# Evacuating the transposed layer-norm tiles from PSUM and splitting them into high and low parts for the next matmuls

A Trainium2 kernel in raw Bass, reviewed for correctness before it was run.

## The reference

~~~python
import jax, jax.numpy as jnp
from jax import lax
import numpy as np
D_MODEL = 1024
BATCH = 1
SEQ = 256
DEPTH = 2
DEC_BATCH = 8
DEC_SEQ = 8
PAST_LEN = 2048
PAGE_SIZE = 128
N_MEM = 256
D_A = 512
K_A = 31
D_B = 1024
K_B = 4
H_B = 8
BW_B = D_B // H_B
LRU_C = 8.0
D_C = 512
H_C = 4
DH_C = D_C // H_C
N_BRANCH = 3
D_IN = 2 * D_A + 2 * D_B + D_C + N_BRANCH * D_MODEL
SPLITS = (2 * D_A, 2 * D_A + D_B, 2 * D_A + 2 * D_B, 2 * D_A + 2 * D_B + D_C)
D_FF = 2816
N_EXPERTS = 8
TOP_K = 2
D_FF_E = 2816
N_DENSE = (DEPTH + 1) // 2
N_MOE = DEPTH // 2
ALPHA = (2.0 * DEPTH) ** 0.25
BETA = (8.0 * DEPTH) ** -0.25
LN_EPS = 1e-5
kernel_name = 'hybrid_conv_rglru_memxattn_decoder_step'
def layer_norm(x, g, b):
    xf = x.astype(jnp.float32)
    mu = jnp.mean(xf, axis=-1, keepdims=True)
    var = jnp.mean(jnp.square(xf - mu), axis=-1, keepdims=True)
    y = (xf - mu) * lax.rsqrt(var + LN_EPS) * g.astype(jnp.float32) + b.astype(jnp.float32)
    return y.astype(x.dtype)
def causal_depthwise_conv(x_full, w, b):
    c = x_full.shape[-1]
    y = lax.conv_general_dilated(x_full, w[:, None, :].astype(x_full.dtype), window_strides=(1,),
                                 padding='VALID', dimension_numbers=('NWC', 'WIO', 'NWC'),
                                 feature_group_count=c)
    return y + b
def rg_lru(x, h0, w_a, b_a, w_x, b_x, lam):
    bsz, t, _ = x.shape
    xh = x.reshape(bsz, t, H_B, BW_B)
    r = jax.nn.sigmoid(jnp.einsum('bthi,hij->bthj', xh, w_a).reshape(bsz, t, D_B) + b_a)
    i = jax.nn.sigmoid(jnp.einsum('bthi,hij->bthj', xh, w_x).reshape(bsz, t, D_B) + b_x)
    log_a = -LRU_C * r.astype(jnp.float32) * jax.nn.softplus(-lam.astype(jnp.float32))
    a = jnp.exp(log_a)
    u = jnp.sqrt(-jnp.expm1(2.0 * log_a)) * (i * x).astype(jnp.float32)
    u = u.at[:, 0].add(a[:, 0] * h0.astype(jnp.float32))
    def combine(left, right):
        return (left[0] * right[0], right[0] * left[1] + right[1])
    _, h = lax.associative_scan(combine, (a, u), axis=1)
    return h.astype(x.dtype), h[:, -1].astype(x.dtype)
def token_mixing(x, buf_a, buf_b, h0, mem_k, mem_v,
                 w_in, b_in, w_conv_a, b_conv_a, ln_a_g, ln_a_b, w_a_out,
                 w_conv_b, b_conv_b, w_rg_a, b_rg_a, w_rg_x, b_rg_x, lru_lambda, w_b_out,
                 w_c_out, w_mix_out):
    bsz, t, _ = x.shape
    z = x @ w_in + b_in
    z_a, z_b, z_g, q, z_m = jnp.split(z, SPLITS, axis=-1)
    u = z_a[..., :D_A] * jax.nn.sigmoid(z_a[..., D_A:])
    u_full = jnp.concatenate([buf_a, u], axis=1)
    c_a = causal_depthwise_conv(u_full, w_conv_a, b_conv_a)
    y_a = jax.nn.silu(layer_norm(c_a, ln_a_g, ln_a_b)) @ w_a_out
    xb_full = jnp.concatenate([buf_b, z_b], axis=1)
    c_b = causal_depthwise_conv(xb_full, w_conv_b, b_conv_b)
    h_seq, h_last = rg_lru(c_b, h0, w_rg_a, b_rg_a, w_rg_x, b_rg_x, lru_lambda)
    y_b = (h_seq * jax.nn.gelu(z_g)) @ w_b_out
    qh = q.reshape(bsz, t, H_C, DH_C)
    s = jnp.einsum('bthd,bmhd->bhtm', qh, mem_k, preferred_element_type=jnp.float32) * (DH_C ** -0.5)
    p = jax.nn.softmax(s, axis=-1)
    o = jnp.einsum('bhtm,bmhd->bthd', p.astype(x.dtype), mem_v).reshape(bsz, t, D_C)
    y_c = o @ w_c_out
    g = jax.nn.sigmoid(z_m).reshape(bsz, t, N_BRANCH, D_MODEL)
    merged = g[:, :, 0] * y_a + g[:, :, 1] * y_b + g[:, :, 2] * y_c
    return (merged @ w_mix_out, u_full[:, -(K_A - 1):], xb_full[:, -(K_B - 1):], h_last)
def swiglu(x, w_g, w_u, w_d):
    return (jax.nn.silu(x @ w_g) * (x @ w_u)) @ w_d
def moe_swiglu(x, w_router, b_router, w_gate, w_up, w_down):
    logits = (x @ w_router + b_router).astype(jnp.float32)
    top_v, top_i = lax.top_k(logits, TOP_K)
    probs = jax.nn.softmax(top_v, axis=-1)
    gates = jnp.sum(jax.nn.one_hot(top_i, N_EXPERTS, dtype=jnp.float32) * probs[..., None], axis=-2).astype(x.dtype)
    out = jnp.zeros_like(x)
    for e in range(N_EXPERTS):
        out = out + gates[..., e:e + 1] * swiglu(x, w_gate[e], w_up[e], w_down[e])
    return out
def setup_inputs(seed: int = 0) -> dict:
    key = jax.random.key(seed)
    ks = jax.random.split(key, 40)
    def nrm(k, shape, scale):
        return jax.random.normal(k, shape, jnp.float32) * scale
    u = jax.random.uniform(ks[20], (DEPTH, D_B), jnp.float32, minval=0.9, maxval=0.999)
    s = u ** (1.0 / LRU_C)
    lru_lambda = jnp.log(s) - jnp.log1p(-s)
    return {
        'x_prompt': nrm(ks[0], (BATCH, SEQ, D_MODEL), 1.0),
        'x_sample': nrm(ks[1], (DEC_BATCH, DEC_SEQ, D_MODEL), 1.0),
        'state_conv_a': nrm(ks[2], (DEPTH, DEC_BATCH, K_A - 1, D_A), 0.5),
        'state_conv_b': nrm(ks[3], (DEPTH, DEC_BATCH, K_B - 1, D_B), 1.0),
        'state_rglru': nrm(ks[4], (DEPTH, DEC_BATCH, D_B), 0.5),
        'cache_mem_k': nrm(ks[5], (DEPTH, DEC_BATCH, N_MEM, H_C, DH_C), 1.0),
        'cache_mem_v': nrm(ks[6], (DEPTH, DEC_BATCH, N_MEM, H_C, DH_C), 1.0),
        'mem_prompt': nrm(ks[7], (BATCH, N_MEM, D_MODEL), 1.0),
        'w_in': nrm(ks[8], (DEPTH, D_MODEL, D_IN), D_MODEL ** -0.5),
        'b_in': nrm(ks[9], (DEPTH, D_IN), 0.02),
        'w_conv_a': nrm(ks[10], (DEPTH, K_A, D_A), K_A ** -0.5),
        'b_conv_a': nrm(ks[11], (DEPTH, D_A), 0.02),
        'ln_a_g': 1.0 + nrm(ks[12], (DEPTH, D_A), 0.02),
        'ln_a_b': nrm(ks[13], (DEPTH, D_A), 0.02),
        'w_a_out': nrm(ks[14], (DEPTH, D_A, D_MODEL), D_A ** -0.5),
        'w_conv_b': nrm(ks[15], (DEPTH, K_B, D_B), K_B ** -0.5),
        'b_conv_b': nrm(ks[16], (DEPTH, D_B), 0.02),
        'w_rg_a': nrm(ks[17], (DEPTH, H_B, BW_B, BW_B), BW_B ** -0.5),
        'b_rg_a': nrm(ks[18], (DEPTH, D_B), 0.02),
        'w_rg_x': nrm(ks[19], (DEPTH, H_B, BW_B, BW_B), BW_B ** -0.5),
        'b_rg_x': nrm(ks[21], (DEPTH, D_B), 0.02),
        'lru_lambda': lru_lambda,
        'w_b_out': nrm(ks[22], (DEPTH, D_B, D_MODEL), D_B ** -0.5),
        'w_mem_kv': nrm(ks[23], (DEPTH, D_MODEL, 2 * D_C), D_MODEL ** -0.5),
        'w_c_out': nrm(ks[24], (DEPTH, D_C, D_MODEL), D_C ** -0.5),
        'w_mix_out': nrm(ks[25], (DEPTH, D_MODEL, D_MODEL), BETA * D_MODEL ** -0.5),
        'ln1_g': 1.0 + nrm(ks[26], (DEPTH, D_MODEL), 0.02),
        'ln1_b': nrm(ks[27], (DEPTH, D_MODEL), 0.02),
        'w_ff_gate': nrm(ks[28], (N_DENSE, D_MODEL, D_FF), D_MODEL ** -0.5),
        'w_ff_up': nrm(ks[29], (N_DENSE, D_MODEL, D_FF), D_MODEL ** -0.5),
        'w_ff_down': nrm(ks[30], (N_DENSE, D_FF, D_MODEL), BETA * D_FF ** -0.5),
        'w_router': nrm(ks[31], (N_MOE, D_MODEL, N_EXPERTS), D_MODEL ** -0.5),
        'b_router': nrm(ks[32], (N_MOE, N_EXPERTS), 0.01),
        'w_e_gate': nrm(ks[33], (N_MOE, N_EXPERTS, D_MODEL, D_FF_E), D_MODEL ** -0.5),
        'w_e_up': nrm(ks[34], (N_MOE, N_EXPERTS, D_MODEL, D_FF_E), D_MODEL ** -0.5),
        'w_e_down': nrm(ks[35], (N_MOE, N_EXPERTS, D_FF_E, D_MODEL), BETA * D_FF_E ** -0.5),
        'ln2_g': 1.0 + nrm(ks[36], (DEPTH, D_MODEL), 0.02),
        'ln2_b': nrm(ks[37], (DEPTH, D_MODEL), 0.02),
    }
def reference(x_prompt, x_sample, state_conv_a, state_conv_b, state_rglru, cache_mem_k, cache_mem_v,
              mem_prompt, w_in, b_in, w_conv_a, b_conv_a, ln_a_g, ln_a_b, w_a_out,
              w_conv_b, b_conv_b, w_rg_a, b_rg_a, w_rg_x, b_rg_x, lru_lambda, w_b_out,
              w_mem_kv, w_c_out, w_mix_out, ln1_g, ln1_b, w_ff_gate, w_ff_up, w_ff_down,
              w_router, b_router, w_e_gate, w_e_up, w_e_down, ln2_g, ln2_b):
    def run_layer(l, x, buf_a, buf_b, h0, mem_k, mem_v):
        mix, nb_a, nb_b, h_last = token_mixing(
            x, buf_a, buf_b, h0, mem_k, mem_v,
            w_in[l], b_in[l], w_conv_a[l], b_conv_a[l], ln_a_g[l], ln_a_b[l], w_a_out[l],
            w_conv_b[l], b_conv_b[l], w_rg_a[l], b_rg_a[l], w_rg_x[l], b_rg_x[l], lru_lambda[l], w_b_out[l],
            w_c_out[l], w_mix_out[l])
        x = layer_norm(ALPHA * x + mix, ln1_g[l], ln1_b[l])
        j = l // 2
        if l % 2 == 0:
            f = swiglu(x, w_ff_gate[j], w_ff_up[j], w_ff_down[j])
        else:
            f = moe_swiglu(x, w_router[j], b_router[j], w_e_gate[j], w_e_up[j], w_e_down[j])
        x = layer_norm(ALPHA * x + f, ln2_g[l], ln2_b[l])
        return x, nb_a, nb_b, h_last
    b_p = x_prompt.shape[0]
    n_mem = mem_prompt.shape[1]
    y_p = x_prompt
    y_s = x_sample
    p_conv_a, p_conv_b, p_h, p_mk, p_mv = [], [], [], [], []
    s_conv_a, s_conv_b, s_h = [], [], []
    for l in range(DEPTH):
        kv = mem_prompt @ w_mem_kv[l]
        mk = kv[..., :D_C].reshape(b_p, n_mem, H_C, DH_C)
        mv = kv[..., D_C:].reshape(b_p, n_mem, H_C, DH_C)
        zero_a = jnp.zeros((b_p, K_A - 1, D_A), x_prompt.dtype)
        zero_b = jnp.zeros((b_p, K_B - 1, D_B), x_prompt.dtype)
        zero_h = jnp.zeros((b_p, D_B), x_prompt.dtype)
        y_p, na, nb, nh = run_layer(l, y_p, zero_a, zero_b, zero_h, mk, mv)
        p_conv_a.append(na)
        p_conv_b.append(nb)
        p_h.append(nh)
        p_mk.append(mk)
        p_mv.append(mv)
        y_s, na, nb, nh = run_layer(l, y_s, state_conv_a[l], state_conv_b[l], state_rglru[l],
                                    cache_mem_k[l], cache_mem_v[l])
        s_conv_a.append(na)
        s_conv_b.append(nb)
        s_h.append(nh)
    return (y_p, y_s, jnp.stack(p_conv_a), jnp.stack(p_conv_b), jnp.stack(p_h), jnp.stack(p_mk), jnp.stack(p_mv),
            jnp.stack(s_conv_a), jnp.stack(s_conv_b), jnp.stack(s_h))
_drawn_inputs = setup_inputs
def setup_inputs(seed=0):
    import zlib
    import numpy as np
    out = dict(_drawn_inputs(seed))
    spreads = {}
    factors = {'b_conv_a': 3.523,
     'ln_a_g': 7.351,
     'ln_a_b': 5.709,
     'b_rg_a': 8.0,
     'b_rg_x': 7.439,
     'b_router': 6.237,
     'cache_mem_k': 3.426,
     'cache_mem_v': 2.96}
    for name, (base, spread) in spreads.items():
        noise = np.random.default_rng([zlib.crc32(name.encode()), seed]).standard_normal(out[name].shape)
        drawn = base * np.exp(spread * noise) if base else spread * noise
        out[name] = __import__('jax').numpy.asarray(drawn.astype(out[name].dtype))
    for name, factor in factors.items():
        out[name] = (out[name] * factor).astype(out[name].dtype)
    return out
~~~

## The kernel before

This version failed with a data race:

~~~text
PsumBankConflict: PSUM bank conflict (core 0): Activation READ(psum) and the earlier DVE READ(psum) both use PSUM bank 3, partitions 0-31, and nothing orders them: the earlier instruction is DVE instruction #504 and engine Activation is only synchronized with DVE instructions through #503. Two engines may not access one 2048-byte PSUM bank within the same 32-partition quadrant at the same time, reads included and whether or not their bytes overlap (here partitions 0-127 on DVE and 0-127 on Activation): the bank is one single-ported RAM per partition and the hardware does not arbitrate. On trn2 the NEFF runs to completion and NRT reports TRAINIUM_NC_ERROR_TYPE_PSUM_COLLISION (NRT_EXEC_COMPLETED_WITH_ERR, code 1004), a colliding read can return corrupted data and a colliding Activation or DVE write is mostly dropped; measured for every pairing of a PE write, an Activation read or write and a DVE read or write in one block, clean across quadrants and across banks. Order the two with a semaphore wait, or put them on different banks. (neuron-cc's scheduler fences such pairs, in a pass concourse does not run; Tile serializes the accesses to each PSUM bank.)
[cut]
~~~

Parts that the change does not touch are left out, as marked.

~~~python
from contextlib import ExitStack
import concourse.bass as bass
from concourse import mybir
F32 = mybir.dt.float32
F32R = mybir.dt.float32r
I32 = mybir.dt.int32
U32 = mybir.dt.uint32
ALU = mybir.AluOpType
ACT = mybir.ActivationFunctionType
AX = mybir.AxisListType
P = 128
DEPTH = 2
D = 1024
KT = D // P
SEQ, DEC, DSEQ = 256, 8, 8
NSAMP = DEC * DSEQ
T = SEQ + NSAMP
TOK = [0, 128, T - 128]
DUP = 64
N_MEM = 256
D_A, K_A = 512, 31
D_B, K_B = 1024, 4
D_C, H_C = 512, 4
JA, JB, JC = D_A // P, D_B // P, D_C // P
D_IN = 2 * D_A + 2 * D_B + D_C + 3 * D
D_FF = 2816
FT = D_FF // P
NE = 8
CAP = T // 2
SIZES = [P, CAP]
ALPHA = (2.0 * DEPTH) ** 0.25
EPS = 1e-5
QSCALE = float(P) ** -0.5
LN_STEPS = len(TOK)
HIST = 1 + JB + 2 + JA
SLOTS = 6
E_SLOTS = 11
SPLITS = 3
AHEAD = 2
UNIT = 1024
SBUF_FIRST, SBUF_END = 16512, 229344
BANKS = 8
TURN = (2, 0, 1)
MAX_TAPS, PROBS_TAP = {15: range(0, 4), 16: range(4, 8), 21: [8], 26: [9]}, 29
BRANCHES = [(2, "yc"), (0, "ya"), (1, "yb")]
Y_TILES = [(t, c, 256) for t in range(3) for c in range(0, D, 256)]
SEG_A = K_A - 1 + DSEQ
SEG_B = K_B - 1 + DSEQ
LEN_A = K_A - 1 + SEQ + DEC * SEG_A
LEN_B = K_B - 1 + SEQ + DEC * SEG_B
_c = 0
COL = {}
# ... lines 53 to 57 left out
NCOL = _c
ZA_U, ZA_G, ZB, ZG, ZQ, ZM = 0, JA, 2 * JA, 2 * JA + JB, 2 * JA + 2 * JB, 2 * JA + 2 * JB + JC
# ... lines 60 to 62 left out
class Plan:
# ... lines 64 to 77 left out
    def step(self, closes=(), unit=None, split=False):
        self.steps += 1
        for key in closes:
            if key not in self.tiles:
                self.tile(*key)
# ... lines 83 to 91 left out
def make_plan():
    p = Plan()
    for l in range(DEPTH):
# ... lines 95 to 102 left out
        for m in range(2):
            p.tile(l, "v", m)
# ... lines 105 to 108 left out
        for b in range(DEC):
            if b % 4 == 0:
                p.tile(l, "ss", b // 4)
# ... lines 112 to 117 left out
        for h in range(H_C):
            p.tile(l, "o", h)
        others = [(p.next_bank + n) % BANKS for n in range(4)]
        p.tile(l, "mean", 0, bank=others[0])
        p.step([(l, "mean", 0)])
        for n in range(KT):
            p.tile(l, "g", 2, n, bank=others[(n + 1) % 4])
        p.tile(l, "var", 0, bank=others[(KT + 1) % 4])
# ... lines 126 to 141 left out
        for n in range(6):
            p.tile(l, "mix", n)
# ... lines 144 to 147 left out
        if l % 2 == 0:
# ... lines 149 to 152 left out
            for n in range(6):
                p.tile(l, "down", n)
# ... lines 155 to 163 left out
    for f in range(0, FT, 2):
        for w in "gu":
            p.tile("e", w, f // 2)
# ... lines 167 to 173 left out
    for n in range(4):
        p.tile("e", "down", n)
# ... lines 176 to 189 left out
def trunk(nc, x0, x0T, chan, rows, hist, stream, router_w, router_b, experts,
# ... lines 191 to 194 left out
    with ExitStack() as ctx:
# ... lines 196 to 206 left out
        def sem(name):
            return ctx.enter_context(nc.semaphore(name))
        psum = ctx.enter_context(nc.psum_tensor("psum", [P, BANKS, 512], F32))
# ... lines 210 to 228 left out
        ARENA = 28248
# ... lines 230 to 232 left out
        def cut(n, a=None):
# ... lines 234 to 236 left out
            v = arena[:, at:at + n]
            return v.rearrange("p (a b) -> p a b", a=a) if a else v
        def cut_r(name, n, a):
            v = place(name, [P, a, n // a], arena_at + 4 * off[0], F32R)
# ... lines 241 to 255 left out
        ca = blocks_of(v, JA, T)
        cb = cut(JB * T, JB)
        v, oTl = share(JC * T, ("oTl", JC, T))
        qT, part = blocks_of(v, JC, T), blocks_of(v, 2, T)
# ... lines 260 to 269 left out
        v, memh, hgh = share(JB * T, ("memh", KT, N_MEM), ("hgh", JB, T))
        rr = blocks_of(v, JB, T)
        gg_flat = cut(JB * T)
        gg = blocks_of(gg_flat, JB, T)
        sa_flat = cut(JA * T)
        sa = blocks_of(sa_flat, JA, T)
        dev = cut(T)
        hist_a = gg_flat[:, 0:JA * DEC * (K_A - 1)].rearrange("p (a b c) -> p a b c", a=JA, b=DEC)
        tail_a = sa_flat[:, 0:JA * 9 * (K_A - 1)].rearrange("p (a b c) -> p a b c", a=JA, b=9)
        hist_b = small[:, 0:192].rearrange("p (a b c) -> p a b c", a=JB, b=DEC)
        h0 = small[:, 192:256].rearrange("p (a b) -> p a b", a=JB)
        tail_b = tails[:, 0:216].rearrange("p (a b c) -> p a b c", a=JB, b=9)
        tail_h = tails[:, 216:288].rearrange("p (a b) -> p a b", a=JB)
        off[0] = 0
        hTh, hTl = cut_r("hTh", FT * T, FT), cut_r("hTl", FT * T, FT)
        dsig = cut(2 * T, 2)
        dlin = cut(2 * T, 2)
        dh = cut(2 * T, 2)
        xaff = cut(2 * T, 2)
        off[0] = 0
        yacc = cut(3 * D, 3)
        xe = cut(KT * CAP, KT)
        he = cut(FT * CAP, FT)
        ye = cut(KT * CAP, KT)
        ys = cut(2 * D, 2)
        pg = cut(2 * T, 2)
        pick = cut(3 * CAP, 3)
        xT = cut(KT * T, KT)
        esig = cut(4 * CAP, 4)
        elin = cut(4 * CAP, 4)
        wr = cut(KT * NE, KT)
        brow = cut(NE)
        lg = cut(3 * NE, 3)
        top = cut(3 * 8, 3)
        topf = cut(3 * 2, 3)
        gate2 = cut(3 * 2, 3)
        den = cut(3)
        m1 = cut(3 * NE, 3)
        m2 = cut(3 * NE, 3)
        hit = cut(3 * NE, 3)
        gates = cut(3 * (2 * NE), 3)
        slot = cut(3 * (2 * NE + 1), 3)
        count = cut(NE)
        nmax = cut(2)
        eps_c = sb("eps_c", [P, 1])
        stats = sb("stats", [P, 3, 2, 6])
        mv = sb("mv", [P, 3, 4])
        lamw = sb("lamw", [P, 6, DEPTH, JB])
        topi = sb("topi", [P, 3, 8], U32)
        slot_full = [sem(f"slot_full{s}") for s in range(E_SLOTS)]
        mm_done = sem("mm_done")
        evac = [sem(f"evac{b}") for b in range(BANKS)]
        x_in, xt_in, par_in = sem("x_in"), sem("xt_in"), sem("par_in")
        memh_ready, meml_ready = sem("memh_ready"), sem("meml_ready")
        x0l_ready, xn_ready, xt_aff = sem("x0l_ready"), sem("xn_ready"), sem("xt_aff")
        oh_ready = sem("oh_ready")
        sah_ready, sal_ready = sem("sah_ready"), sem("sal_ready")
        hgh_ready, hgl_ready = sem("hgh_ready"), sem("hgl_ready")
        mgh_ready, mgl_ready = sem("mgh_ready"), sem("mgl_ready")
        ln_in = sem("ln_in")
        hi_done, lo_done = sem("hi_done"), sem("lo_done")
        xth_ready = sem("xth_ready")
        dhh_ready, dhl_ready = sem("dhh_ready"), sem("dhl_ready")
        hist_in, hist_small_in = sem("hist_in"), sem("hist_small_in")
        router_in = sem("router_in")
        kv_out, tail_a_out, tail_b_out, h_out, y_out = (sem("kv_out"), sem("tail_a_out"), sem("tail_b_out"),
                                                        sem("h_out"), sem("y_out"))
        const_step, const_ready = sem("const_step"), sem("const_ready")
        pool_step = sem("pool_step")
        hist_ready = sem("hist_ready")
        tails_ready = sem("tails_ready")
        htail_ready = sem("htail_ready")
        dve_step = sem("dve_step")
# ... lines 343 to 367 left out
        def turn_slot(k):
            k %= E_SLOTS
            return (n_units + k) % SLOTS if k < SLOTS else k
        stream_loads = [len(range(s, n_units, SLOTS)) if s < SLOTS else 0 for s in range(E_SLOTS)]
        def filled(eng, *key, i=None):
            v = plan.tiles[key].done
            eng.wait_ge(mm_done, v if i is None else i * plan.per_steps + v)
        def emptied_before(eng, *key, i):
            t = plan.tiles[key]
            eng.wait_ge(evac[t.bank], i * plan.per_use + (t.use + 1 - plan.per_use))
        def emptied(eng, *key, i=None):
            t = plan.tiles[key]
            eng.wait_ge(evac[t.bank], t.use + 1 if i is None else i * plan.per_use + (t.use + 1))
        def frees(ins, *key):
            ins.then_inc(evac[plan.tiles[key].bank], 1)
# ... lines 383 to 404 left out
        def make_hi(act, u):
            q = plan.split[u]
            slot_wait(act, u)
            if q >= SPLITS:
                act.wait_ge(mm_done, split_steps[q - SPLITS])
            act.copy(wh[:, q % SPLITS, :], ring[:, u % SLOTS, :]).then_inc(hi_done, 1)
        def make_lo(pool, u):
            q = plan.split[u]
            pool.wait_ge(hi_done, q + 1)
            pool.tensor_tensor(wl[:, q % SPLITS, :], ring[:, u % SLOTS, :], wh[:, q % SPLITS, :].bitcast(F32),
                               ALU.subtract).then_inc(lo_done, 1)
        def near(u, step):
            return (plan.split[u] < sum(done <= step for done in split_steps) + AHEAD and
# ... lines 418 to 422 left out
        def seg_b(j, k, n):
            return zb[:, j, K_B - 1 + SEQ:LEN_B].rearrange("p (b s) -> p b s", b=DEC)[:, :, k:k + n]
        def col(l, name, n=0, w=1):
            c = COL[name] + n
            return par[:, l, c:c + w]
# ... lines 428 to 485 left out
        def _(pool):
            pool.dma_start(cb, x0T).then_inc(xt_in, 16)
            pool.dma_start(par[:], chan.rearrange("l p c -> p l c")).then_inc(par_in, 16)
            pool.memset(ones[:], 1.0).then_inc(const_step, 1)
# ... lines 490 to 501 left out
            for l in range(DEPTH):
# ... lines 503 to 548 left out
                pool.wait_ge(h_ready, l + 1)
                pool.tensor_copy(tail_h[:, :, 0:1], cb[:, :, SEQ - 1:SEQ]).then_inc(htail_ready, 1)
                pool.tensor_copy(tail_h[:, :, 1:9], cb[:, :, SEQ + DSEQ - 1:T:DSEQ]).then_inc(htail_ready, 1)
                pool.wait_ge(htail_ready, 2 * (l + 1))
                pool.dma_start(o_h[l], tails[:, 216:288]).then_inc(h_out, 16)
# ... lines 554 to 572 left out
        def _(act):
# ... lines 574 to 580 left out
            for k in range(KT):
                act.copy(xTh[:, k], cb[:, k]).then_inc(xth_ready, 1)
            split_for(tile_of(0, "za", 0).done)
            act.wait_ge(spl_ask, 1)
            act.activation(lamw[:, 1], lamw[:, 0], ACT.Exp).then_inc(spl_exp, 1)
            def scaled(out, l, name, ln, k):
                return act.activation(out, bank(l, name, k)[:, 0:T], ACT.Identity, scale=col(l, ln + "_g", k),
                                      bias=col(l, ln + "_b", k))
# ... lines 589 to 591 left out
            for l in range(DEPTH):
# ... lines 593 to 648 left out
                for n in range(H_C):
                    made(l, "o", n)
                    act.copy(oTh[:, n], bank(l, "o", n)[:, 0:T]).then_inc(oh_ready, 1)
                made(l, "var", 0)
                frees(act.activation(dev, bank(l, "var", 0)[:, 0:T], ACT.Sqrt, scale=1.0 / D_A,
                                     bias=eps_c[:, 0:1]), l, "var", 0)
                act.wait_ge(lna_norm, l + 1)
                for n in range(JA):
                    act.activation(sg[:, n], ca[:, n], ACT.Sigmoid, scale=col(l, "ln_a_g", n),
                                   bias=col(l, "ln_a_b", n)).then_inc(lna_sig, 1)
                split_for(tile_of(l, "yc", 3).done)
                for n in range(JA):
                    act.wait_ge(lna_done, JA * l + n + 1)
                    act.copy(sah[:, n], sa[:, n]).then_inc(sah_ready, 1)
                split_for(tile_of(l, "yc", KT - 1).done)
                act.wait_ge(spl_ready, 1)
                act.wait_ge(meml_ready, 2 * (l + 1))
                for n in range(JB):
                    made(l, "rg", n)
                    frees(act.activation(rr[:, n], bank(l, "rg", n)[:, 0:T], ACT.Sigmoid,
                                         bias=col(l, "b_rg_a", n)), l, "rg", n)
                act.wait_ge(conv_a_tap, K_A * (l + 1))
                act.wait_ge(tails_ready, 2 * (JA + JB) * (l + 1))
                for n in range(JB):
                    made(l, "rg", JB + n)
                    frees(act.activation(ig[:, n], bank(l, "rg", JB + n)[:, 0:T], ACT.Sigmoid,
                                         bias=col(l, "b_rg_x", n)), l, "rg", JB + n)
                for n in range(JB):
                    emptied(act, l, "rg", n)
# ... lines 678 to 685 left out
                    if n == 3:
                        act.wait_ge(a2_ready, l + 1)
                        act.activation(rr, rr, ACT.Sqrt, scale=-1.0).then_inc(root_ready, 1)
                split_for(tile_of(l, "ya", 3).done)
                for n in range(JB):
                    act.wait_ge(hg_ready, JB * l + n + 1)
                    act.copy(hgh[:, n], gg[:, n]).then_inc(hgh_ready, 1)
                for n in range(KT):
                    gates_of(1, n, "ya")
                for n in range(KT):
                    split_for(tile_of(l, "yb", n).done)
                    act.wait_ge(mg_ready, KT * l + n + 1)
                    act.copy(mgh[:, n], mg[:, n]).then_inc(mgh_ready, 1)
                split_for(tile_of(l, "mix", 0).done)
                layer_norm_std(act, 2 * l)
                if l % 2 == 0:
                    split_for(tile_of(l, "xt", 0).done)
                    for k in range(KT):
                        filled(act, l, "xt", k)
                        scaled(xTh[:, k], l, "xt", "ln1", k).then_inc(xth_ready, 1)
                    for f in range(FT):
                        split_for(tile_of(l, "g", f).done)
                        filled(act, l, "g", f)
                        if f >= 2:
                            emptied(act, l, "g", f - 2)
                        act.activation(dsig[:, f % 2], bank(l, "g", f)[:, 0:T], ACT.Sigmoid).then_inc(dsig_ready, 1)
                        if f:
                            split_for(tile_of(l, "u", f - 1).done)
                            emptied(act, l, "u", f - 1)
                            act.copy(hTh[:, f - 1], dh[:, (f - 1) % 2]).then_inc(dhh_ready, 1)
                    split_for(tile_of(l, "u", FT - 1).done)
                    emptied(act, l, "u", FT - 1)
                    act.copy(hTh[:, FT - 1], dh[:, (FT - 1) % 2]).then_inc(dhh_ready, 1)
                    split_for(tile_of(l, "down", 0).done)
                    layer_norm_std(act, 2 * l + 1)
                    for k in range(KT):
                        filled(act, l, "xt2", k)
                        scaled(xTh[:, k], l, "xt2", "ln2", k).then_inc(xth_ready, 1)
                else:
                    for k in range(KT):
                        filled(act, l, "xt", k)
                        frees(scaled(xT[:, k], l, "xt", "ln1", k), l, "xt", k)
            act.wait_ge(top_ready, 1)
            act.activation(gate2[:, :, 1], gate2[:, :, 0], ACT.Exp).then_inc(exp_ready, 1)
            for n in range(4):
                filled(act, "gather0", n)
                frees(act.copy(pair(xe, n), bank_pair("gather0", n)), "gather0", n)
            def turn(i, cap):
                for f in range(FT // 2):
                    filled(act, "e", "g", f, i=i)
                    if f >= 2:
                        emptied(act, "e", "g", f - 2, i=i)
                    act.activation(pair(esig, f % 2, cap), bank_pair("e", "g", f, cap=cap), ACT.Sigmoid)\
                        .then_inc(esig_ready, 1)
                for n in range(4):
                    filled(act, "e", "gather", n, i=i)
                    frees(act.copy(pair(xe, n), bank_pair("e", "gather", n)), "e", "gather", n)
                for n in range(4):
                    filled(act, "e", "down", n, i=i)
                    frees(act.copy(pair(ye, n, cap), bank_pair("e", "down", n, cap=cap)), "e", "down", n)
                for n in range(4):
                    filled(act, "e", "yt", n, i=i)
                    r, g, c, w = yt_place(n, cap)
                    frees(act.copy(ys[0:r, g, c:c + w], bank("e", "yt", n)[0:r, 0:w]), "e", "yt", n)
            turns(act, turn)
            layer_norm_std(act, 2 * DEPTH - 1)
        @block.vector
        def _(dve):
# ... lines 754 to 758 left out
            def mac(out, in0, scalar, in1):
                return dve.scalar_tensor_tensor(out=out, in0=in0, scalar=scalar, in1=in1, op0=ALU.mult, op1=ALU.add)
            def over(v, n):
                return v.unsqueeze(1).to_broadcast([P, n, v.shape[-1]])
            def normalise(n, v):
# ... lines 764 to 766 left out
                for m, t in enumerate(TURN):
                    dve.wait_ge(bn_done, 6 * n + 2 * m + 2)
                    dve.bn_aggr(mv[:, t, 0:2], stats[:, t]).then_inc(var_ready, 1)
                for m, t in enumerate(TURN):
                    dve.wait_ge(std_ready, 3 * n + m + 1)
                    link(dve.reciprocal(mv[:, t, 2:3], mv[:, t, 2:3]))
                    dve.tensor_scalar(v[:, t, :], v[:, t, :], mv[:, t, 0:1], mv[:, t, 2:3],
                                      ALU.subtract, ALU.mult).then_inc(xn_ready, 1)
            def gain_bias(n, v):
                dve.wait_ge(xn_ready, 3 * (n + 1))
                dve.wait_ge(ln_in, 16 * (n + 1))
                for t in range(3):
                    dve.tensor_tensor(v[:, t, :], v[:, t, :], lnp[:, 0, :], ALU.mult).then_inc(xg_ready, 1)
                for t in range(3):
                    dve.wait_ge(xg_ready, 3 * n + t + 1)
                    dve.tensor_tensor(v[:, t, :], v[:, t, :], lnp[:, 1, :], ALU.add).then_inc(x_ready, 1)
                dve.wait_ge(x_ready, 3 * (n + 1))
            def turned_lo(l, name, ln, first):
                for k in range(KT):
                    filled(dve, l, name, k)
                    dve.tensor_scalar(xaff[:, k % 2], bank(l, name, k)[:, 0:T], col(l, ln + "_g", k),
                                      col(l, ln + "_b", k), ALU.mult, ALU.add).then_inc(xt_aff, 1)
                    dve.wait_ge(xth_ready, first + k + 1)
                    dve.wait_ge(xt_aff, first - KT + k + 1)
                    frees(dve.tensor_tensor(xTl[:, k], xaff[:, k % 2], xTh[:, k].bitcast(F32), ALU.subtract),
                          l, name, k)
                    emptied(dve, l, name, k)
            def residual(l, name):
                for t in TURN:
                    for c in range(2):
                        n = 2 * t + c
                        filled(dve, l, name, n)
                        frees(dve.scalar_tensor_tensor(out=x[:, t, 512 * c:512 * c + 512],
                                                       in0=x[:, t, 512 * c:512 * c + 512], scalar=ALPHA,
                                                       in1=bank(l, name, n), op0=ALU.mult, op1=ALU.add), l, name, n)
                for n in range(6):
                    emptied(dve, l, name, n)
            def hidden_lo(f):
                dve.wait_ge(dhh_ready, f + 1)
                dve.tensor_tensor(hTl[:, f], dh[:, f % 2], hTh[:, f].bitcast(F32), ALU.subtract)\
                   .then_inc(dhl_ready, 1)
            for k in range(KT):
                dve.wait_ge(xth_ready, k + 1)
                dve.tensor_tensor(xTl[:, k], cb[:, k], xTh[:, k].bitcast(F32), ALU.subtract).then_inc(x0l_ready, 1)
            dve.memset(eps_c[:], EPS).then_inc(eps_ready, 1)
            dve.wait_ge(par_in, 16)
            lam = par[:, :, COL["lam"]:COL["lam"] + JB]
            link(dve.tensor_scalar(lamw[:, 2], lam, -1.0, None, ALU.mult))
            dve.tensor_tensor(lamw[:, 0], lam, lamw[:, 2], ALU.min).then_inc(spl_ask, 1)
            dve.wait_ge(spl_exp, 1)
            link(dve.tensor_scalar(lamw[:, 0], lamw[:, 1], 2.0, None, ALU.add))
            link(dve.reciprocal(lamw[:, 0], lamw[:, 0]))
            link(dve.tensor_tensor(lamw[:, 0], lamw[:, 0], lamw[:, 1], ALU.mult))
            link(dve.tensor_tensor(lamw[:, 3], lamw[:, 0], lamw[:, 0], ALU.mult))
            link(dve.tensor_scalar(lamw[:, 4], lamw[:, 3], 1.0 / 17, 1.0 / 15, ALU.mult, ALU.add))
            for k in (13, 11, 9, 7, 5, 3, 1):
                link(dve.tensor_tensor(lamw[:, 4], lamw[:, 4], lamw[:, 3], ALU.mult))
                link(dve.tensor_scalar(lamw[:, 4], lamw[:, 4], 1.0 / k, None, ALU.add))
            link(dve.tensor_tensor(lamw[:, 4], lamw[:, 4], lamw[:, 0], ALU.mult))
            link(dve.tensor_scalar(lamw[:, 4], lamw[:, 4], 2.0, None, ALU.mult))
            link(dve.tensor_scalar(lamw[:, 2], lamw[:, 2], 0.0, None, ALU.max))
            link(dve.tensor_tensor(lamw[:, 4], lamw[:, 4], lamw[:, 2], ALU.add))
            dve.tensor_scalar(spl[:].rearrange("p (l j) -> p l j", l=DEPTH), lamw[:, 4], -8.0, None, ALU.mult)\
               .then_inc(spl_ready, 1)
            for l in range(DEPTH):
                def conv_b(j0):
                    for j in (j0, j0 + 1):
                        emptied(dve, l, "zb", j)
                    for k in range(K_B):
                        for j in (j0, j0 + 1):
                            w = col(l, "w_conv_b", K_B * j + k)
                            for out, in_ in ((cb[:, j, 0:SEQ], zb[:, j, k:k + SEQ]),
                                             (samp(cb[:, j, SEQ:T]), seg_b(j, k, DSEQ))):
                                if k == 0:
                                    ins = dve.tensor_scalar(out, in_, w, col(l, "b_conv_b", j), ALU.mult, ALU.add)
                                else:
                                    ins = mac(out, in_, w, out)
                        if k < K_B - 1:
                            link(ins)
                        else:
                            ins.then_inc(conv_b_done, 1)
                dve.wait_ge(hist_ready, HIST * (l + 1))
                for j in range(JA):
                    filled(dve, l, "za", 2 * j)
                    emptied(dve, l, "za", 2 * j + 1)
                    b = col(l, "b_in", ZA_U + j)
                    z = bank(l, "za", 2 * j)
                    dve.scalar_tensor_tensor(out=ua[:, j, K_A - 1:K_A - 1 + SEQ], in0=z[:, 0:SEQ], scalar=b,
                                             in1=sg[:, j, 0:SEQ], op0=ALU.add, op1=ALU.mult).then_inc(glu_done, 1)
                    dve.wait_ge(glu_done, 2 * (JA * l + j) + 1)
                    dve.scalar_tensor_tensor(out=seg_a(j, K_A - 1, DSEQ), in0=samp(z[:, SEQ:T]), scalar=b,
                                             in1=samp(sg[:, j, SEQ:T]), op0=ALU.add, op1=ALU.mult)\
                       .then_inc(glu_done, 1)
                    dve.wait_ge(glu_done, 2 * (JA * l + j + 1))
# ... lines 861 to 865 left out
                for k in range(1, K_A):
                    if k == 2:
                        for n, u in enumerate(mem_units[2 * l:2 * l + 2]):
                            dve.wait_ge(memh_ready, 2 * l + n + 1)
                            dve.tensor_tensor(meml[:, 4 * n:4 * n + 4].rearrange("p a b -> p (a b)"),
                                              ring[:, u % SLOTS, :],
                                              memh[:, 4 * n:4 * n + 4].rearrange("p a b -> p (a b)").bitcast(F32),
                                              ALU.subtract).then_inc(meml_ready, 1)
                    if k in MAX_TAPS:
                        for n in MAX_TAPS[k]:
# ... lines 876 to 911 left out
                for j in range(JA):
                    dve.tensor_scalar(sa[:, j], ca[:, j], col(l, "ln_a_g", j), col(l, "ln_a_b", j),
                                      ALU.mult, ALU.add).then_inc(sa_lin, 1)
                for j in range(JA):
                    dve.wait_ge(sa_lin, JA * l + j + 1)
# ... lines 917 to 927 left out
                def add_gated(br, yk, n, done):
# ... lines 929 to 931 left out
                    emptied(dve, l, yk, n)
                    dve.tensor_tensor(mg[:, n], mg[:, n], part[:, n % 2], ALU.add).then_inc(done, 1)
                dve.wait_ge(a_ready, JB * (l + 1))
                link(dve.tensor_tensor(w_b, aa, aa, ALU.mult))
# ... lines 936 to 951 left out
                dve.tensor_tensor_scan(cb.rearrange("p a b -> p (a b)"), aa.rearrange("p a b -> p (a b)"),
                                       ig_flat, 0.0, ALU.mult, ALU.add).then_inc(h_ready, 1)
                dve.wait_ge(h_ready, l + 1)
                for n in range(JB):
                    dve.tensor_tensor(gg[:, n], gg[:, n], cb[:, n], ALU.mult).then_inc(hg_ready, 1)
                for n in range(JB):
                    dve.wait_ge(hgh_ready, JB * l + n + 1)
# ... lines 959 to 1018 left out
            dve.tensor_copy(topf[:], topi[:, :, 0:2]).then_inc(lg_zero, 1)
            dve.tensor_tensor(gate2[:, :, 0:1], top[:, :, 1:2], top[:, :, 0:1], ALU.subtract).then_inc(top_ready, 1)
            dve.wait_ge(lg_zero, 2)
            lanes = over(iota[:, 0:NE], 3)
# ... lines 1023 to 1047 left out
            link(dve.tensor_scalar(nmax[:, 1:2], nmax[:, 0:1], float(CAP), float(NE), ALU.is_gt, ALU.mult))
            dve.tensor_scalar(nvi[:], nmax[:, 1:2], float(NE), None, ALU.add).then_inc(nv_ready, 1)
            for t in range(3):
                ins = dve.tensor_tensor(m1[:, t, :], m1[:, t, :], hit[:, t, :], ALU.mult)
# ... lines 1052 to 1060 left out
            def turn(i, cap):
# ... lines 1062 to 1080 left out
                for n, (t, c, w) in enumerate(Y_TILES):
                    filled(dve, "e", "y", n, i=i)
                    frees(dve.scalar_tensor_tensor(out=yacc[:, t, c:c + w], in0=bank("e", "y", n)[:, 0:w],
                                                   scalar=gates[:, t, bass.ds(i, 1)], in1=yacc[:, t, c:c + w],
                                                   op0=ALU.mult, op1=ALU.add), "e", "y", n)
            nv = turns(dve, turn)
            for n in range(len(Y_TILES) - BANKS, len(Y_TILES)):
# ... lines 1088 to 1091 left out
        def _(pe):
# ... lines 1093 to 1096 left out
            def blocks(key, hi, lo, width, kt=KT, unit=None):
                h, low = (v.rearrange("p (k n) -> p k n", n=P) for v in (unit or parts(pe, *key)))
                take(pe, *key)
                for k in range(kt):
                    out = bank(*key)[:, 0:width]
                    pe.matmul(out, h[:, k], hi[:, k], start=(k == 0), stop=False)
                    pe.matmul(out, h[:, k], lo[:, k], start=False, stop=False)
                    ins = pe.matmul(out, low[:, k], hi[:, k], start=False, stop=(k == kt - 1))
                step(ins)
            def rows_of(key, k, nk, hi, lo, tiles=6):
                h, low = parts(pe, *key)
                if k == 0:
                    for n in range(tiles):
                        take(pe, key[0], key[1], n)
                for t, r0 in enumerate(TOK):
                    for c in range(2):
                        out, cs = bank(key[0], key[1], 2 * t + c), slice(512 * c, 512 * c + 512)
                        pe.matmul(out, hi[:, r0:r0 + P], h[:, cs], start=(k == 0), stop=False)
                        pe.matmul(out, hi[:, r0:r0 + P], low[:, cs], start=False, stop=False)
                        ins = pe.matmul(out, lo[:, r0:r0 + P], h[:, cs], start=False, stop=(k == nk - 1))
                step(ins)
            def turn_x(l, name, n):
                for m, t in enumerate(TURN):
                    pe.wait_ge(xn_ready, 3 * (n - 1) + m + 1)
                    for k in range(KT):
                        if m == 0:
                            take(pe, l, name, k)
                        ins = pe.transpose(bank(l, name, k)[:, TOK[t]:TOK[t] + P], x[:, t, P * k:P * k + P],
                                           ident[:])
                        if m == 2:
                            step(ins)
            pe.wait_ge(const_ready, 3)
            pe.wait_ge(x0l_ready, KT)
            for l in range(DEPTH):
                if l:
                    for k in range(KT):
                        emptied(pe, l - 1, "xt2", k)
                for n in range(2 * JA):
                    blocks((l, "za", n), xTh, xTl, T)
                for n in range(JC):
                    blocks((l, "q", n), xTh, xTl, T)
                pe.wait_ge(meml_ready, 2 * (l + 1))
                for n in range(H_C):
                    blocks((l, "k", n), memh, meml, N_MEM)
                for c in range(4):
                    h, low = parts(pe, l, "v", c)
                    for m in range(2):
                        if c == 0:
                            take(pe, l, "v", m)
                        for k in (2 * c, 2 * c + 1):
                            out, cs = bank(l, "v", m), slice(512 * (k % 2), 512 * (k % 2) + 512)
                            ms = slice(P * m, P * m + P)
                            pe.matmul(out, memh[:, k, ms], h[:, cs], start=(k == 0), stop=False)
                            pe.matmul(out, memh[:, k, ms], low[:, cs], start=False, stop=False)
                            ins = pe.matmul(out, meml[:, k, ms], h[:, cs], start=False, stop=(k == KT - 1))
                    step(ins)
# ... lines 1153 to 1160 left out
                for b in range(DEC):
                    blocks((l, "zb", b), xTh, xTl, T)
                    w = weights(pe, l, "ck", b)
                    if b % 4 == 0:
# ... lines 1165 to 1169 left out
                for n in range(JB):
                    blocks((l, "zg", n), xTh, xTl, T)
                for n in range(H_C + 1):
                    take(pe, l, "pt", n)
# ... lines 1174 to 1203 left out
                for br, yk in BRANCHES:
                    for n in range(KT):
                        if br == 2:
                            attend(n)
                        blocks((l, "g", br, n), xTh, xTl, T)
                    if br == 2:
                        pe.wait_ge(dev_ready, l + 1)
# ... lines 1211 to 1219 left out
                    if br == 2:
                        for h in range(H_C):
                            emptied(pe, l, "o", h)
                    else:
                        pe.wait_ge(sal_ready, JA * (l + 1))
                    hi, lo = (oTh, oTl) if br == 2 else (sah, sal)
                    for n in range(KT):
                        if n % 2 == 0:
                            h, low = parts(pe, l, yk, n // 2)
                        half = slice(512 * (n % 2), 512 * (n % 2) + 512)
                        blocks((l, yk, n), hi, lo, T, kt=4, unit=(h[:, half], low[:, half]))
                    if br == 2:
                        pe.wait_ge(conv_b_done, 4 * (l + 1))
                        for n in range(2 * JB):
                            if n % JB == 0:
                                w = weights(pe, l, "rg", n // JB)
                            take(pe, l, "rg", n)
                            j = n % JB
                            step(pe.matmul(bank(l, "rg", n)[:, 0:T], w[:, P * j:P * j + P], cb[:, j],
                                           start=True, stop=True))
                for k in range(KT):
                    pe.wait_ge(mgl_ready, KT * l + k + 1)
                    rows_of((l, "mix", k), k, KT, mgh[:, k], mgl[:, k])
                turn_x(l, "xt", 2 * l + 1)
                for k in range(KT):
                    emptied(pe, l, "xt", k)
                if l % 2 == 0:
                    for f in range(0, FT, 2):
                        for w in "gu":
                            for n in (f, f + 1):
                                blocks((l, w, n), xTh, xTl, T)
                    for f in range(FT):
                        pe.wait_ge(dhl_ready, f + 1)
                        rows_of((l, "down", f), f, FT, hTh[:, f], hTl[:, f])
                    turn_x(l, "xt2", 2 * l + 2)
            pe.wait_ge(router_in, 32)
            take(pe, "router")
            for t, r0 in enumerate(TOK):
                for k in range(KT):
                    ins = product(bank("router")[:, NE * t:NE * t + NE], xT[:, k, r0:r0 + P], wr[:, k], k, KT)
            step(ins)
            take(pe, "pos")
            pe.wait_ge(hit_ready, 1)
            for t in range(3):
                for s in range(t + 1):
                    product(bank("pos")[:, NE * t:NE * t + NE], (upper if s == t else ones)[:], hit[:, s], s, t + 1)
            for s in range(3):
                ins = product(bank("pos")[:, 3 * NE:4 * NE], ones[:], hit[:, s], s, 3)
# ... lines 1268 to 1367 left out
def kernel(**inputs):
# ... lines 1369 to 1391 left out
    args = [nc.dram_tensor(n, v.shape, F32, kind="ExternalInput").ap() for n, v in arrays.items()]
    args += [nc.dram_tensor(n, s, F32, kind="ExternalOutput").ap() for n, s in outs.items()]
# ... lines 1394 to 1404 left out
~~~

## The change

After each layer norm that feeds the `xt` or `xt2` tiles of the even layer, the transposed activations in PSUM need gain and bias and must be stored as a rounded high part `xTh` plus a remainder `xTl`. The new version lets only the Vector engine read each PSUM bank: it writes the scaled tile into `xaff` in SBUF and frees the bank at once. The Scalar engine then copies `xaff` into `xTh`, and the Vector engine subtracts to get `xTl`, running one tile behind. `xaff` grows to three buffers to allow that overlap, and one counter, `xtl_ready`, tells the Tensor engine when each complete set of operands is ready.

~~~diff
--- before.py
+++ after.py
@@ -284,9 +284,9 @@
         hTh, hTl = cut_r("hTh", FT * T, FT), cut_r("hTl", FT * T, FT)
         dsig = cut(2 * T, 2)
         dlin = cut(2 * T, 2)
         dh = cut(2 * T, 2)
-        xaff = cut(2 * T, 2)
+        xaff = cut(3 * T, 3)
         off[0] = 0
         yacc = cut(3 * D, 3)
         xe = cut(KT * CAP, KT)
         he = cut(FT * CAP, FT)
@@ -320,9 +320,9 @@
         mm_done = sem("mm_done")
         evac = [sem(f"evac{b}") for b in range(BANKS)]
         x_in, xt_in, par_in = sem("x_in"), sem("xt_in"), sem("par_in")
         memh_ready, meml_ready = sem("memh_ready"), sem("meml_ready")
-        x0l_ready, xn_ready, xt_aff = sem("x0l_ready"), sem("xn_ready"), sem("xt_aff")
+        xtl_ready, xn_ready = sem("xtl_ready"), sem("xn_ready")
         oh_ready = sem("oh_ready")
         sah_ready, sal_ready = sem("sah_ready"), sem("sal_ready")
         hgh_ready, hgl_ready = sem("hgh_ready"), sem("hgl_ready")
         mgh_ready, mgl_ready = sem("mgh_ready"), sem("mgl_ready")
@@ -700,10 +700,10 @@
                 layer_norm_std(act, 2 * l)
                 if l % 2 == 0:
                     split_for(tile_of(l, "xt", 0).done)
                     for k in range(KT):
-                        filled(act, l, "xt", k)
-                        scaled(xTh[:, k], l, "xt", "ln1", k).then_inc(xth_ready, 1)
+                        emptied(act, l, "xt", k)
+                        act.copy(xTh[:, k], xaff[:, k % 3]).then_inc(xth_ready, 1)
                     for f in range(FT):
                         split_for(tile_of(l, "g", f).done)
                         filled(act, l, "g", f)
                         if f >= 2:
@@ -718,10 +718,10 @@
                     act.copy(hTh[:, FT - 1], dh[:, (FT - 1) % 2]).then_inc(dhh_ready, 1)
                     split_for(tile_of(l, "down", 0).done)
                     layer_norm_std(act, 2 * l + 1)
                     for k in range(KT):
-                        filled(act, l, "xt2", k)
-                        scaled(xTh[:, k], l, "xt2", "ln2", k).then_inc(xth_ready, 1)
+                        emptied(act, l, "xt2", k)
+                        act.copy(xTh[:, k], xaff[:, k % 3]).then_inc(xth_ready, 1)
                 else:
                     for k in range(KT):
                         filled(act, l, "xt", k)
                         frees(scaled(xT[:, k], l, "xt", "ln1", k), l, "xt", k)
@@ -781,17 +781,21 @@
                     dve.wait_ge(xg_ready, 3 * n + t + 1)
                     dve.tensor_tensor(v[:, t, :], v[:, t, :], lnp[:, 1, :], ALU.add).then_inc(x_ready, 1)
                 dve.wait_ge(x_ready, 3 * (n + 1))
             def turned_lo(l, name, ln, first):
+                def low(k):
+                    dve.wait_ge(xth_ready, first + k + 1)
+                    dve.tensor_tensor(xTl[:, k], xaff[:, k % 3], xTh[:, k].bitcast(F32), ALU.subtract)\
+                       .then_inc(xtl_ready, 1)
                 for k in range(KT):
                     filled(dve, l, name, k)
-                    dve.tensor_scalar(xaff[:, k % 2], bank(l, name, k)[:, 0:T], col(l, ln + "_g", k),
-                                      col(l, ln + "_b", k), ALU.mult, ALU.add).then_inc(xt_aff, 1)
-                    dve.wait_ge(xth_ready, first + k + 1)
-                    dve.wait_ge(xt_aff, first - KT + k + 1)
-                    frees(dve.tensor_tensor(xTl[:, k], xaff[:, k % 2], xTh[:, k].bitcast(F32), ALU.subtract),
-                          l, name, k)
-                    emptied(dve, l, name, k)
+                    if k >= 3:
+                        dve.wait_ge(xtl_ready, first + k - 2)
+                    frees(dve.tensor_scalar(xaff[:, k % 3], bank(l, name, k)[:, 0:T], col(l, ln + "_g", k),
+                                            col(l, ln + "_b", k), ALU.mult, ALU.add), l, name, k)
+                    if k >= 1:
+                        low(k - 1)
+                low(KT - 1)
             def residual(l, name):
                 for t in TURN:
                     for c in range(2):
                         n = 2 * t + c
@@ -806,9 +810,9 @@
                 dve.tensor_tensor(hTl[:, f], dh[:, f % 2], hTh[:, f].bitcast(F32), ALU.subtract)\
                    .then_inc(dhl_ready, 1)
             for k in range(KT):
                 dve.wait_ge(xth_ready, k + 1)
-                dve.tensor_tensor(xTl[:, k], cb[:, k], xTh[:, k].bitcast(F32), ALU.subtract).then_inc(x0l_ready, 1)
+                dve.tensor_tensor(xTl[:, k], cb[:, k], xTh[:, k].bitcast(F32), ALU.subtract).then_inc(xtl_ready, 1)
             dve.memset(eps_c[:], EPS).then_inc(eps_ready, 1)
             dve.wait_ge(par_in, 16)
             lam = par[:, :, COL["lam"]:COL["lam"] + JB]
             link(dve.tensor_scalar(lamw[:, 2], lam, -1.0, None, ALU.mult))
@@ -1125,13 +1129,12 @@
                                            ident[:])
                         if m == 2:
                             step(ins)
             pe.wait_ge(const_ready, 3)
-            pe.wait_ge(x0l_ready, KT)
+            pe.wait_ge(xtl_ready, KT)
             for l in range(DEPTH):
                 if l:
-                    for k in range(KT):
-                        emptied(pe, l - 1, "xt2", k)
+                    pe.wait_ge(xtl_ready, 3 * KT)
                 for n in range(2 * JA):
                     blocks((l, "za", n), xTh, xTl, T)
                 for n in range(JC):
                     blocks((l, "q", n), xTh, xTl, T)
@@ -1240,11 +1243,13 @@
                 for k in range(KT):
                     pe.wait_ge(mgl_ready, KT * l + k + 1)
                     rows_of((l, "mix", k), k, KT, mgh[:, k], mgl[:, k])
                 turn_x(l, "xt", 2 * l + 1)
-                for k in range(KT):
-                    emptied(pe, l, "xt", k)
-                if l % 2 == 0:
+                if l % 2 == 1:
+                    for k in range(KT):
+                        emptied(pe, l, "xt", k)
+                else:
+                    pe.wait_ge(xtl_ready, 2 * KT)
                     for f in range(0, FT, 2):
                         for w in "gu":
                             for n in (f, f + 1):
                                 blocks((l, w, n), xTh, xTl, T)
~~~

## The check

The check is the build for the chip, then a run in the instruction-level simulator with its race detector on. The run must end, and the outputs must be finite and agree with the reference within bounds. The ways it can end:

A. it passes
B. a data race: two accesses to the same memory (SBUF, PSUM or DRAM) that nothing orders, a PSUM bank conflict among them
C. a semaphore race: a wait that different increments can meet, or an increment or clear that is not ordered with a wait and can change what the wait sees
D. deadlock or hang: instructions wait on each other for ever, whether the build finds the cycle, the simulator stops, or the run times out
E. NaN or inf turns up in an output or on the way
F. wrong values: finite, but they differ from the reference by more than the check allows
G. a read of memory that was never written or still holds another tile's data, or an access out of bounds
H. the build refuses the kernel: no space, an operand or instruction that the hardware rules do not allow, or a check of the builder such as low-precision accumulation
I. the chip stops the program with an error

## The review, before the run

**The reported conflict.** Previously ACT's `scaled(xTh[:, k], ...)` and DVE's `tensor_scalar(xaff...)` both waited only for `filled` and read the same bank. The Trainium skill, "PSUM — Partial Sum Buffer", states that two engines' reads of one bank and quadrant collide. For the split `xt` and `xt2` tiles, the only PSUM reader is now DVE's `tensor_scalar`. ACT waits on `emptied(act, l, "xt", k)` and reads SBUF. The odd layer keeps ACT as reader and releaser, and PE still waits there with `emptied(pe, l, "xt", k)`.

**evac counts.** Each tile is still freed exactly once, now by the `tensor_scalar`. The threshold `t.use + 1` cannot be met by a later use of the bank. PE issues no new tile before `xtl_ready` reaches 2*KT or 3*KT, which needs all eight ACT copies.

**xtl_ready counts.** The initial split gives 8, `xt` brings it to 16, `xt2` to 24. PE waits for 8, 16 and 24. The old waits on `xth_ready` and `xt_aff` imply that `first` is 8 for `xt` and 16 for `xt2`. All increments come from DVE in order, and only layer 0 takes the split path.

**xaff, three slots.**
- Read after write: `low(k)` waits for `xth_ready >= first + k + 1`. That ACT copy waited on the evac increment of `tensor_scalar` k, so DVE's own write is also complete.
- Reuse: tile k >= 3 waits for `xtl_ready >= first + k - 2`, which is exactly `low(k-3)`. That in turn waited for ACT copy k-3. With k=3 and first=8 the wait is for 9.
- From `xt` to `xt2`: the first three writes have no explicit wait, but `filled` for `xt2` follows PE's wait for 2*KT.

**Deadlock.** DVE issues ts0, ts1, low0, ts2, low1, then waits for low0, which is already issued. `low(k-1)` needs ACT copy k-1, which needs only ts(k-1). The final `low(KT - 1)` closes the count. `split_for` stands before the ACT loop as it did, so weight splitting cannot be trapped in a new cycle.

**xTh and xTl reuse.** ACT overwrites `xTh` only after a DVE read that followed `filled`, so PE's earlier matmuls are complete. DVE overwrites `xTl` after the same wait. PE reads both after the full `xtl_ready` count, which covers ACT's copies transitively.

**x in place.** All transposes have finished once DVE passes `filled` for k=7, so a later `gain_bias` is still safe. Dropping DVE's `emptied` self-waits removes nothing that `low` relies on.

**Numerics.** `xTh` is a rounded copy of `xaff` and `xTl` the remainder of the same value. This is cleaner than before, when the two engines evaluated the affine separately.

**Space and aliasing.** The dense layout is 2*7040 + 3*640 + 960 = 16960 words, inside 28248. The new words are 16640 to 16960, shared with some mixing buffer. If the arena is exactly full, counting back from its end puts `dev` at 27928, `sa_flat` at 26648, `gg_flat` at 24088 and the `memh` block at 21528. The early loads for the next layer therefore lie clear. Layer 0 readers of the new words precede `filled` through PE order, or `std_ready` for ACT. Layer 1 ACT and DVE writers that depend on `za` follow PE's wait for 3*KT. A Pool write or an outgoing DMA on those words would need its own ordering, which the excerpt does not show.

**Least trust.** The extra 320 words of `xaff` deserve the least trust. After them come the parts beyond the old stopping point: the dense block, layer 1 and the experts, which may hold another unordered pair. A leftover use of `x0l_ready` or `xt_aff` in omitted code would stop the build, but none is visible.

Chances: A 77%, B 10%, C 2%, D 3%, E 1%, F 3%, G 1%, H 2%, I 1%.

Forecast: A

## The result

The version passed the check.

## Why

The earlier run decides the main point. It failed with "Activation READ(psum) and the earlier DVE READ(psum) both use PSUM bank 3", two reads with nothing to order them. The old code had such pairs in the `xt` and `xt2` tiles of the even layer: `scaled(xTh[:, k], l, "xt", "ln1", k)` on ACT and `dve.tensor_scalar(xaff[:, k % 2], bank(l, name, k)[:, 0:T], ...)` on DVE each waited for `filled` on its tile, and neither waited for the other. The new version has one reader there, and the check passes.

**ACT against DVE on `xaff`.** DVE frees the bank with its `tensor_scalar`, so `emptied(act, l, "xt", k)` now means two things: the bank is released and the tile in `xaff` is complete. Had ACT kept `filled`, it could have copied `xaff` before DVE wrote it, an SBUF race.

**PE against the operands.** Previously `frees` stood on the subtract, so an empty bank also meant that `xTl` was written. Now the bank is freed before ACT copies and before DVE subtracts. PE therefore needs another signal, and `pe.wait_ge(xtl_ready, 2 * KT)` and `pe.wait_ge(xtl_ready, 3 * KT)` give it. Keeping `emptied(pe, l, "xt", k)` on the even layer would have let the gate matmuls read `xTh` and `xTl` too early.

The counts are 8 increments from the initial split, 8 from `xt` and 8 from `xt2`, so the three waits stand at 8, 16 and 24. All come from DVE. Each subtract follows `dve.wait_ge(xth_ready, first + k + 1)`, so the full count also covers ACT's copies. The old wait `first - KT + k + 1` on a counter that began at zero fits a `first` of 8 and then 16; the calls that pass it are left out.

**Reuse of `xaff`.** DVE's order is tile 0, tile 1, subtract 0, tile 2, subtract 1, tile 3. Tile 3 takes slot 0 again and waits for `first + k - 2`, which is 9 for `xt`: subtract 0 has completed. ACT's copy 0 had finished earlier still, because subtract 0 waited for it. So ACT's read is already covered by the wait in `low`, and the added wait orders DVE's new write after its own old read. For `xt2` the first three writes lean on `filled`, since PE makes those tiles only after its wait for 16.

**Progress.** Subtract k-1 waits for an ACT copy whose own wait is for tile k-1, issued earlier on DVE. The last subtract stands outside the loop as `low(KT - 1)`. Without that call the counter would end at 15 and PE would wait for 16 for ever.

**The odd layer.** ACT is still both reader and releaser through `frees(scaled(xT[:, k], l, "xt", "ln1", k), ...)`, and PE keeps its `emptied` wait there.

**What is not settled.** The tool text names a bank and DVE instruction #504 but no tile, so the excerpt, with its lines left out, does not tie that report to one trip. The 320 extra words of `xaff` share the arena with mixing buffers, and some accesses to those are left out. The pass shows that no conflict was reported there, without showing which wait does the work. No version that drops one of the new waits was run, and the speed of the new order was not run.

## On a chip

The pass shows ordering and values under the simulator; a run on a chip was not made. The Trainium skill, "PSUM — Partial Sum Buffer", says that a collision on silicon ends with an error status and can return wrong data, so a chip run would test the same removal of the second reader. How the chip rounds `act.copy` into the float32r `xTh` is supported by nothing shown.

## The review in hindsight

The review forecast A, and the result agrees. Two steps decided it. First, it noticed that `evac` now fires at the `tensor_scalar`, and checked that PE no longer takes an empty bank as proof that `xTh` and `xTl` are written. Second, it put numbers on `xtl_ready` (8, 16, 24) and on the reuse of `xaff` (9 at tile 3).

The arena paragraph is weaker. It counts back from the end "If the arena is exactly full", which no printed line confirms, and it says openly that a Pool write or an outgoing DMA would need ordering that the excerpt does not show. The pass reports no conflict there, but it does not prove that layout.

The `xaff` item could have said more plainly that ACT's read is already finished by the wait in `low`, and that the new `xtl_ready` wait orders DVE against itself.

## What to carry to other kernels

When two engines need the same PSUM tile, let one read it into SBUF and hand the copy on, or order the two with a semaphore, because even two reads of one bank and quadrant collide when they overlap in time. When a release moves earlier, list every waiter that took the old release to mean something else as well, and check that each still has a signal that covers it. Then count that signal over every phase that raises it. In a software pipeline, check that the step left over after the loop is issued, or the final count is never reached.
